# A change to a kernel

A Trainium2 kernel in Tile. Each change is traced through the code before it is run; then its result is given, and at the end why.

## The inputs

From the reference program:

~~~python
D_MODEL = 1024
BATCH = 1
SEQ = 1024
DEPTH = 1
DEC_BATCH = 8
DEC_SEQ = 4
PAST_LEN = 2048
PAGE_SIZE = 128
HEAD_DIM = 64
MIX_WIDTH = D_MODEL
ATT_WIDTH = MIX_WIDTH // 2
CONV_DIM = MIX_WIDTH - ATT_WIDTH
N_Q_HEADS = ATT_WIDTH // HEAD_DIM
N_KV_HEADS = 2
GQA_GROUP = N_Q_HEADS // N_KV_HEADS
CONV_GROUPS = CONV_DIM // HEAD_DIM
CONV_WIDTH = 3
WINDOW = 128
BLOCK = 128
N_BUCKETS = 32
MAX_DISTANCE = 128
D_FF = 2816
D_PLE = 256
RMS_EPS = 1e-6
IN_COLS = ATT_WIDTH + 2 * N_KV_HEADS * HEAD_DIM + 3 * CONV_DIM
NEG_INF = -1e30
kernel_name = "hybrid_swa_shortconv_macaron_decoder_step"
_drawn_inputs = setup_inputs
def setup_inputs(seed: int = 0) -> dict:
    key = jax.random.key(seed)
    ks = jax.random.split(key, 32)
    f32 = jnp.float32
    def nrm(k, shape, scale):
        return jax.random.normal(k, shape, f32) * scale
    def gain(k, shape):
        return 1.0 + 0.05 * jax.random.normal(k, shape, f32)
    win = min(WINDOW, PAST_LEN)
    D = D_MODEL
    return {
        "x_prompt": nrm(ks[0], (BATCH, SEQ, D), 1.0),
        "x_sample": nrm(ks[1], (DEC_BATCH, DEC_SEQ, D), 1.0),
        "p_prompt": nrm(ks[2], (DEPTH, BATCH, SEQ, D_PLE), 1.0),
        "p_sample": nrm(ks[3], (DEPTH, DEC_BATCH, DEC_SEQ, D_PLE), 1.0),
        "cache_k": nrm(ks[4], (DEPTH, DEC_BATCH, win, N_KV_HEADS, HEAD_DIM), 1.0),
        "cache_v": nrm(ks[5], (DEPTH, DEC_BATCH, win, N_KV_HEADS, HEAD_DIM), 1.0),
        "state_conv": nrm(ks[6], (DEPTH, DEC_BATCH, CONV_WIDTH - 1, CONV_DIM), 1.0),
        "rel_bias": nrm(ks[7], (N_BUCKETS, N_Q_HEADS), 0.5),
        "g_ffn1": gain(ks[8], (DEPTH, D)),
        "w1_gate": nrm(ks[9], (DEPTH, D, D_FF), D ** -0.5),
        "w1_up": nrm(ks[10], (DEPTH, D, D_FF), D ** -0.5),
        "w1_down": nrm(ks[11], (DEPTH, D_FF, D), D_FF ** -0.5),
        "g_mix": gain(ks[12], (DEPTH, D)),
        "w_in": nrm(ks[13], (DEPTH, D, IN_COLS), D ** -0.5),
        "q_norm": gain(ks[14], (DEPTH, HEAD_DIM)),
        "k_norm": gain(ks[15], (DEPTH, HEAD_DIM)),
        "sinks": nrm(ks[16], (DEPTH, N_Q_HEADS), 1.0),
        "w_conv": nrm(ks[17], (DEPTH, CONV_WIDTH, CONV_DIM), CONV_WIDTH ** -0.5),
        "w_out": nrm(ks[18], (DEPTH, MIX_WIDTH, D), MIX_WIDTH ** -0.5),
        "g_ffn2": gain(ks[19], (DEPTH, D)),
        "w2_gate": nrm(ks[20], (DEPTH, D, D_FF), D ** -0.5),
        "w2_up": nrm(ks[21], (DEPTH, D, D_FF), D ** -0.5),
        "w2_down": nrm(ks[22], (DEPTH, D_FF, D), D_FF ** -0.5),
        "g_ple": gain(ks[23], (DEPTH, D)),
        "w_ple_gate": nrm(ks[24], (DEPTH, D, D), D ** -0.5),
        "w_ple_proj": nrm(ks[25], (DEPTH, D_PLE, D), D_PLE ** -0.5),
    }
def setup_inputs(seed=0):
    import zlib
    import numpy as np
    out = dict(_drawn_inputs(seed))
    spreads = {}
    factors = {'q_norm': 8.0, 'sinks': 8.0, 'g_ffn2': 3.669, 'g_ple': 7.761}
    for name, (base, spread) in spreads.items():
        noise = np.random.default_rng([zlib.crc32(name.encode()), seed]).standard_normal(out[name].shape)
        drawn = base * np.exp(spread * noise) if base else spread * noise
        out[name] = __import__('jax').numpy.asarray(drawn.astype(out[name].dtype))
    for name, factor in factors.items():
        out[name] = (out[name] * factor).astype(out[name].dtype)
    return out
~~~

## The kernel

This version passes the check below. Parts that the changes do not touch are left out, as marked.

~~~python
from contextlib import ExitStack
import concourse.bass as bass
import concourse.tile as tile
from concourse import mybir
from concourse._compat import with_exitstack
F32 = mybir.dt.float32
F32R = mybir.dt.float32r
I32 = mybir.dt.int32
AF = mybir.ActivationFunctionType
ALU = mybir.AluOpType
AX = mybir.AxisListType
P = 128
D = 1024
KT = 8
SEQ = 1024
NS = 32
NT = 1056
NB = 8
FF = 22
EPS = 1e-6
NEG = -1e30
CS = [0, 384, 768]
CW = [384, 384, 288]
CT = [3, 3, 3]
# ... lines 25 to 31 stand in the diff
WC = 32
GQ, GK = 44, 45
SK, SKS = 46, 54
BD = 56
BO = 64
NVEC = 66
HALF = [slice(0, 64), slice(64, 128)]
ARENA = 49152
OPAT = [
    {1: 8448, 2: 10560, 3: 12672, 5: 14784, 6: 16896, 7: 19008, 4: 21120, 0: 35776},
    {1: 23232, 2: 25344, 3: 27456, 0: 29568, 4: 29568, 7: 35776},
]
# ... lines 44 to 57 stand in the diff
URAW = [42560, 43584]
URAW2 = [6144, 7168]
MIXAT = [0, 3072, 42560]
SLOT = [21504 + 1056 * i for i in range(9)] + [46720, 47776]
WOUT2 = [21504 + 2048 * i for i in range(4)]
@with_exitstack
def tile_decoder_layer(
    ctx, tc, xT, peT, vecs, ident_d, table, onehot, w1gu, w1d, win, wout, w2gu, w2d, wpp, wpg,
    kcT, vc, stT, yT, kwpT, vwp, cvp, kwsT, vws, cvs,
):
# ... lines 68 to 71 left out
    small = ctx.enter_context(tc.tile_pool(name="small", bufs=2))
    dram = ctx.enter_context(tc.tile_pool(name="dram", bufs=1, space=bass.MemoryType.DRAM))
# ... lines 74 to 77 left out
    def at(name, o, n, dt=F32, rows=P):
        assert o + n <= ARENA
        key = (name, o, n)
        if key not in placed:
            placed[key] = nc.alloc_sbuf_tensor_at(f"{name}_a{o}", [P, n], dt, offset=base + 4 * o).ap()
        return placed[key][:rows]
    xr = at("x", 0, KT * NT).rearrange("p (k t) -> p k t", k=KT)
    X = [xr[:, k] for k in range(KT)]
# ... lines 86 to 93 left out
    def psb(pool=None):
        return (pool or mm).tile([P, 512], F32, name="ps", tag="ps")
    now = [0]
# ... lines 97 to 106 left out
        while flag not in flags:
# ... lines 108 to 110 left out
    st = {"dma": 0, "split": 0, "done": 0, "end": 0}
# ... lines 112 to 120 left out
    def split_one():
        i = st["split"]
        pump_dma()
        raw = raws.pop(i)
        hi = at("whi", unit_at(i), 1024, F32R)
        lo = at("wlo", unit_at(i) + 1024, 1024, F32R)
        nc.scalar.copy(out=hi, in_=raw)
# ... lines 128 to 136 left out
        while i not in parts:
# ... lines 138 to 140 left out
    def wdone(i):
        assert i == st["done"], (i, st)
        parts.pop(i)
        st["done"] += 1
    def tick(split=True):
        now[0] += 1
        if split and can_split():
            split_one()
        while queue and min(queue)[0] <= now[0]:
            run_first()
    def drain():
        while queue:
            run_first()
    UNIT = {}
    def add_units(name, ap, n):
        UNIT[name] = len(units)
        for i in range(n):
            units.append(ap[i])
    add_units("win", win, 18)
    add_units("wout", wout, 8)
    add_units("wpg", wpg, 8)
# ... lines 162 to 168 stand in the diff
    ones = const.tile([P, 1], F32, name="ones")
    nc.vector.memset(ones, 1.0)
    nc.scalar.dma_start(out=vec, in_=vecs)
    nc.scalar.dma_start(out=ident, in_=ident_d)
    warm = wtile("warm", shape=[P, P])
    nc.vector.memset(warm, 0.0)
    wps = psb(sm)
    for _ in range(12):
        nc.tensor.matmul(wps[:, :P], lhsT=warm, rhs=warm, start=True, stop=True)
    xnh, xnl = [None] * 3, [None] * 3
    accs = [None] * 3
    rbs = {}
    def rsqrt_chain(*parts):
# ... lines 182 to 186 left out
        for _ in range(3):
# ... lines 188 to 194 left out
        rsqrt_chain((ms, y, small.tile([P, n], F32, name="nt", tag=f"nt{n}", bufs=1 if n > 6 else 2)))
    def tiles_of(c):
        return [(i, i * P, min(P, CW[c] - i * P)) for i in range(CT[c])]
    def cols(c):
# ... lines 199 to 205 stand in the diff
            sq = wtile("sq")
            nc.scalar.activation(out=sq[:, :W], in_=X[k][:, cols(c)], func=AF.Square)
            nc.gpsimd.tensor_tensor(out=accs[c], in0=accs[c], in1=sq[:, :W], op=ALU.add)
    def xn_tiles(c):
        W = CW[c]
# ... lines 211 to 217 stand in the diff
        nc.vector.scalar_tensor_tensor(out=xnl[c][k], in0=X[k][:, cols(c)], scalar=gc, in1=xnh[c][k].bitcast(F32), op0=ALU.mult, op1=ALU.subtract)
    def rb_of(name, s):
        if name not in rbs:
            rbs[name] = slot(s, [P, NT], F32, "rb")
        return rbs[name]
    def norm_r(c, name, s, d=2):
        W = CW[c]
        def stat():
            p2 = psb(sm)
            ms = small.tile([P, 3], F32, name="pms", tag="pms")
            r = small.tile([P, 3], F32, name="pr", tag="pr")
            nc.vector.memset(ms, 1.0)
            for i, o, n in tiles_of(c):
                nc.tensor.matmul(p2[:n, i:i + 1], lhsT=accs[c][:, o:o + n], rhs=ones, start=True, stop=True)
            nf = 3 if c < 2 else 2
            nc.vector.tensor_scalar(out=ms[:, :nf], in0=p2[:, :nf], scalar1=1.0 / D, scalar2=EPS, op0=ALU.mult, op1=ALU.add)
            if nf < 3:
                nc.vector.tensor_scalar(out=ms[:NS, 2:3], in0=p2[:NS, 2:3], scalar1=1.0 / D, scalar2=EPS, op0=ALU.mult, op1=ALU.add)
            small_chain(ms, r, 3)
            p3 = psb(sm)
            for i, o, n in tiles_of(c):
                nc.tensor.matmul(p3[:, o:o + n], lhsT=r[:n, i:i + 1].broadcast_to([n, P]), rhs=ident[:n, :n], start=True, stop=True)
            nc.scalar.copy(out=rb_of(name, s)[:, cols(c)], in_=p3[:, :W])
            flags.add((name, c))
        after(d, stat)
# ... lines 243 to 259 stand in the diff
    def split(hi, lo, src, neg=False):
        if neg:
            nc.scalar.activation(out=hi, in_=src, func=AF.Identity, scale=-1.0)
            nc.vector.scalar_tensor_tensor(out=lo, in0=src, scalar=-1.0, in1=hi.bitcast(F32), op0=ALU.mult, op1=ALU.subtract)
        else:
            nc.scalar.copy(out=hi, in_=src)
            nc.vector.tensor_tensor(out=lo, in0=src, in1=hi.bitcast(F32), op=ALU.subtract)
    wn_ = [0]
    def wload(gu, j):
        r = []
        for i in range(4):
            t = at("wr", WRAW + 512 * (wn_[0] % 6), 512)
            wn_[0] += 1
            nc.sync.dma_start(out=t, in_=gu[j, i])
            r.append(t)
        return r
    def whl(base):
        return at("wh", base, 512, F32R), at("wl", base + 512, 512, F32R)
    class Weights:
        def __init__(self, gu, j):
            r = wload(gu, j)
            s = [at("ws", WS + 512 * i, 512) for i in range(4)]
            add = nc.gpsimd.tensor_tensor
            add(out=s[0], in0=r[2], in1=r[3], op=ALU.add)
            add(out=s[1], in0=s[0], in1=r[0], op=ALU.add)
            add(out=s[2], in0=r[0], in1=r[2], op=ALU.add)
            add(out=s[3], in0=s[1], in1=r[1], op=ALU.add)
            self.of = {1: r[0], 2: r[1], 3: s[3], 4: r[3], 5: s[0], 6: s[1], 7: s[2]}
            self.w = {}
        def split(self, o):
            self.w[o] = whl(WAT[o])
            split(self.w[o][0], self.w[o][1], self.of[o])
        def __getitem__(self, o):
            return self.w[o]
    def lead_weights(gu, j):
        r = wload(gu, j)
        places = [WAT[6], WAT[7], WAT[3], WS] if j % 2 else [WAT[1], WAT[2], WAT[5], WAT[4]]
        w = []
        for i in range(4):
            w.append(whl(places[i]))
            nc.scalar.copy(out=w[i][0], in_=r[i])
            nc.vector.tensor_tensor(out=w[i][1], in0=r[i], in1=w[i][0].bitcast(F32), op=ALU.subtract)
# ... lines 302 to 309 stand in the diff
    def op_pair(c, o, part, kp):
        return op_t(c, o, part, kp).rearrange("p (k t) -> p k t", k=2)
    def op_k(c, o, part, k):
        return op_t(c, o, part, k // 2)[:, HH * (k % 2):HH * (k % 2 + 1)]
# ... lines 314 to 319 stand in the diff
                ks = slice(k * P, (k + 1) * P)
                last = k == 3
                bh, bl = op_k(self.ch, o, 0, k), op_k(self.ch, o, 1, k)
                nc.tensor.matmul(ps[:, :HH], lhsT=wh[:, ks], rhs=bh, start=(start and k == 0), stop=False, skip_group_check=True)
                nc.tensor.matmul(ps[:, :HH], lhsT=wl[:, ks], rhs=bh, start=False, stop=False, skip_group_check=True)
                nc.tensor.matmul(ps[:, :HH], lhsT=wh[:, ks], rhs=bl, start=False, stop=last, skip_group_check=True)
        def step(self, o):
            if o == 1:
                self.b = psb()
            elif o == 5:
                self.c = psb()
            elif o == 2:
                self.a = psb()
            ps = self.b if o in (1, 6, 7, 4) else self.c if o in (5, 3) else self.a
            self.product(o, ps, o in (1, 5, 2))
# ... lines 335 to 340 stand in the diff
                of.step(o)
    gn = [0]
    def g_tile():
# ... lines 344 to 359 stand in the diff
            nc.scalar.activation(out=th, in_=g, func=AF.Tanh, scale=0.5)
            nc.vector.scalar_tensor_tensor(out=g, in0=th, scalar=1.0, in1=g, op0=ALU.add, op1=ALU.mult)
        def out1(self):
            nc.scalar.copy(out=self.g[:, 0], in_=self.b[:, :HH])
        def out5(self):
            pass
        def out2(self):
            nc.vector.tensor_tensor(out=self.g[:, 0], in0=self.a[:, :HH], in1=self.g[:, 0], op=ALU.add)
            self.silu(0)
        def out6(self):
            nc.scalar.copy(out=self.g[:, 1], in_=self.b[:, :HH])
        def out7(self):
            self.u = wtile("u", shape=[P, HH])
            nc.vector.tensor_copy(out=self.u, in_=self.c[:, :HH])
            nc.vector.scalar_tensor_tensor(out=self.u, in0=self.b[:, :HH], scalar=-1.0, in1=self.u, op0=ALU.mult, op1=ALU.subtract)
        def out3(self):
            nc.vector.tensor_tensor(out=self.g[:, 1], in0=self.c[:, :HH], in1=self.g[:, 1], op=ALU.add)
            self.silu(1)
# ... lines 378 to 384 stand in the diff
            blocks = [(w[2 * row], (1, 0)[h]), (w[2 * row + 1], (2, 3)[h])]
            for bi, ((wh, wl), o) in enumerate(blocks):
                for k in range(4):
                    ks = slice(k * P, (k + 1) * P)
                    bh, bl = op_k(c, o, 0, k), op_k(c, o, 1, k)
                    first, last = bi == 0 and k == 0, bi == 1 and k == 3
                    nc.tensor.matmul(ps[:, :HH], lhsT=wh[:, ks], rhs=bh, start=first, stop=False)
                    nc.tensor.matmul(ps[:, :HH], lhsT=wl[:, ks], rhs=bh, start=False, stop=False)
                    nc.tensor.matmul(ps[:, :HH], lhsT=wh[:, ks], rhs=bl, start=False, stop=last)
            return ps
        for h in range(2):
            ps = halfmm(0, h)
            th = th_tile()
            nc.scalar.activation(out=th, in_=ps[:, :HH], func=AF.Tanh, scale=0.5)
            nc.vector.scalar_tensor_tensor(out=g[:, h], in0=th, scalar=1.0, in1=ps[:, :HH], op0=ALU.add, op1=ALU.mult)
            yield
        for h in range(2):
            ps = halfmm(1, h)
            nc.vector.tensor_tensor(out=g[:, h], in0=ps[:, :HH], in1=g[:, h], op=ALU.mult)
# ... lines 404 to 422 left out
    def n_stat(c):
# ... lines 424 to 428 left out
        rows = [(0, P), (P, P), (2 * P, HH - 2 * P)]
# ... lines 430 to 448 left out
    def split_op(c, o, kp, src, neg=False):
        split(op_pair(c, o, 0, kp), op_pair(c, o, 1, kp), src, neg)
    def n_y(c, kp, g, j):
# ... lines 452 to 456 left out
        for h in range(2):
            split_op(c, ((1, 0), (2, 3))[j][h], kp, block(c, 2 * kp + 4 * j, h))
    tmp3 = lambda name: wtile(name, shape=[P, 2, HH])
    def n_t5(c, kp):
        t = tmp3("nt1")
        nc.gpsimd.tensor_tensor(out=t, in0=block(c, 2 * kp, 0), in1=block(c, 2 * kp, 1), op=ALU.subtract)
        split_op(c, 5, kp, t)
    tcell = {}
    def n_t7(c, kp):
        t = tcell[c, kp] = tmp3("nt3")
        nc.gpsimd.tensor_tensor(out=t, in0=block(c, 2 * kp, 1), in1=block(c, 2 * kp + 4, 1), op=ALU.subtract)
        split_op(c, 7, kp, t, True)
    def n_t6(c, kp):
        t = tmp3("nt2")
        nc.gpsimd.tensor_tensor(out=t, in0=tcell[c, kp], in1=block(c, 2 * kp, 0), op=ALU.subtract)
        split_op(c, 6, kp, t)
        tcell[c, kp] = t
    def n_t4(c, kp):
        t = tmp3("nt4")
        nc.gpsimd.tensor_tensor(out=t, in0=tcell[c, kp], in1=block(c, 2 * kp + 4, 0), op=ALU.add)
# ... lines 477 to 483 stand in the diff
            for _ in lead_group(lead[j], j, c, g_tile()):
                for _ in range(per):
                    if bg:
                        bg.pop(0)()
                now[0] += 1
        n1 = len(bg)
        lead[1] = lead_weights(gu, 1)
        run(0, 0, -(-n1 // 8))
        run(1, 0, -(-n1 // 8))
        while bg:
            bg.pop(0)()
        for kp in range(2):
            for f in (n_t5, n_t7, n_t6, n_t4):
                bg.append(lambda f=f, kp=kp: f(0, kp))
        for kp in range(2):
            bg.append(lambda kp=kp: n_t5(1, kp))
        run(0, 1)
        lead[2] = lead_weights(gu, 2)
        run(1, 1)
        run(2, 0)
        while bg:
            bg.pop(0)()
        run(2, 1)
        w = Weights(gu, LEAD)
        for o in OPS:
            w.split(o)
        for kp in range(2):
            for f in (n_t7, n_t6, n_t4):
                f(1, kp)
        prev = None
# ... lines 514 to 616 stand in the diff
    def bias_table():
        tb = const.tile([33, 8], F32, name="tb")
        oh = wtile("oh", shape=[33, TBL])
        nc.gpsimd.dma_start(out=tb, in_=table)
        nc.gpsimd.dma_start(out=oh, in_=onehot)
        ps = psb(sm)
        nc.tensor.matmul(ps[:8, :TBL], lhsT=tb, rhs=oh, start=True, stop=True)
        t = wtile("tbv", shape=[8, TBL])
        nc.vector.tensor_copy(out=t, in_=ps[:8, :TBL])
        nc.gpsimd.dma_start(out=tb_d, in_=t)
        flat = tb_d.rearrange("h m -> (h m)")
        nc.gpsimd.dma_start(out=rep_d, in_=flat.unsqueeze(0).broadcast_to([P, PITCH]))
    pv = peT.rearrange("p (k t) -> p k t", k=2)
    PL = 14784
    praw = [at("praw", PL + 1056 * k, 1056) for k in range(2)]
    ph = [at("peh", PL + 2112 + 1056 * k, 1056, F32R) for k in range(2)]
    pl = [at("pel", PL + 4224 + 1056 * k, 1056, F32R) for k in range(2)]
    qraw = [at("wppr", PL + 6336 + 1024 * k, 1024) for k in range(2)]
    qh = [at("wpph", PL + 8384 + 1024 * k, 1024, F32R) for k in range(2)]
    ql = [at("wppl", PL + 10432 + 1024 * k, 1024, F32R) for k in range(2)]
# ... lines 637 to 673 left out
    steps0 = chunk0_steps(G1)
    for k in range(KT):
        n_square(0, k)
    steps0.pop(0)()
# ... lines 678 to 680 left out
    while steps0:
        steps0.pop(0)()
    lw1 = lead_weights(w1gu, 0)
    for k in range(KT):
        nc.sync.dma_start(out=chunk(k, 1), in_=xin[:, k, HC:NT])
# ... lines 686 to 688 left out
    for m in range(4, 8):
        for c in range(2):
            pe_group(m, c)
    for k in range(KT):
# ... lines 693 to 720 stand in the diff
    ks = [slot(0, [P, 1056], F32R, "ks0"), slot(10, [P, 1056], F32R, "ks1")]
    kend = at("kend", 31520, 160)
    vtm = slot(1, [P, 8, P], F32, "vtm")
    vsm = at("vsm", 44864, P, rows=NS)
# ... lines 725 to 727 left out
    misc = at("misc", 31008, 512)
# ... lines 729 to 731 left out
    sst = at("sst", 14592, 64).rearrange("p (i b s) -> p i b s", i=4, b=8)
    rep_f = rep_d.rearrange("q m -> (q m)")
    rows = rep_f[127:127 + 127 * (PITCH - 1)].rearrange("(q r) -> q r", r=PITCH - 1)
    lastrow = rep_f[127 + 127 * (PITCH - 1):]
    for h in range(8):
        o = h * TBL
        nc.gpsimd.dma_start(out=bias[h // 4][:127, h % 4], in_=rows[:, o:o + 256])
# ... lines 739 to 751 left out
        W = CW[c]
        kg = wtile("kg")
        sq = wtile("ksq")
        nc.vector.tensor_tensor(out=kg[:, :W], in0=ps[:, :W], in1=rbc("nm", c), op=ALU.mult)
# ... lines 756 to 787 left out
        W = CW[c]
        vT = wtile("vT")
        nc.vector.tensor_tensor(out=vT[:, :W], in0=ps[:, :W], in1=rbc("nm", c), op=ALU.mult)
# ... lines 791 to 807 left out
        W = CW[c]
        sq = wtile("qsq")
        z = wtile("qz")
        nc.vector.tensor_tensor(out=z[:, :W], in0=ps[:, :W], in1=rbc("nm", c), op=ALU.mult)
# ... lines 812 to 841 left out
    def block_tasks(b):
        c, qo = b // 3, (b % 3) * P
        k0 = (b - 1) * P if b else 0
        kw = 256 if b else P
        bo_ = 256 - kw
        S, PT, cell = [None, None], [None, None], {}
        def split():
            qh = slot(8, [P, 4, 2, P], F32R, "qh")
            ql = at("ql", 31008, 512, F32R).rearrange("p (i q) -> p i q", i=4)
            cell["q"] = qh, ql
            for kv in range(2):
                own, other = HALF[kv], HALF[1 - kv]
                q = mix[c][own, :, qo:qo + P][:, 0:4]
                nc.scalar.copy(out=qh[own, :, kv], in_=q)
                nc.scalar.copy(out=qh[other, :, kv], in_=q)
                nc.vector.tensor_tensor(out=ql[own], in0=q, in1=qh[own, :, kv].bitcast(F32), op=ALU.subtract)
# ... lines 858 to 878 left out
        def softmax(kv):
# ... lines 880 to 885 left out
            nm = small.tile([P, 4], F32, name="nm", tag="nm")
# ... lines 887 to 913 left out
    def sample_tasks():
        S, PT = [None, None], [None, None]
        def scores(kv):
# ... lines 917 to 931 left out
            nm = small.tile([P, 1], F32, name="snm", tag="snm")
# ... lines 933 to 970 left out
        for d, fn in lst:
            after(t0 + d, fn)
    for c in range(3):
        ps = proj(U0, c)
# ... lines 975 to 978 left out
        ps = proj(U0 + 1, c)
# ... lines 980 to 997 left out
        for d, fn in lst:
# ... lines 999 to 1002 left out
    def half():
# ... lines 1004 to 1006 left out
    def proj2(u, c):
        wh, wl = wget(u)
        ps = psb()
        W = CW[c]
        for k in range(KT):
            ks = slice(k * P, (k + 1) * P)
# ... lines 1013 to 1019 left out
        W = CW[c]
# ... lines 1021 to 1092 left out
        ps = proj(UO + m, c)
# ... lines 1094 to 1098 left out
    steps0 = chunk0_steps(G2)
    lw2 = None
    order = [(m, c) for m0 in (0, 4) for c in (0, 1) for m in range(m0, m0 + 4)] + [(m, 2) for m in range(KT)]
    for m, c in order:
        if (m, c) == (0, 1):
            while st["split"] < 26:
                split_one()
            load_xm(range(5, KT))
# ... lines 1107 to 1109 left out
        tick()
        if c == 1:
            n_square(0, m)
            nc.sync.dma_start(out=xs_d[:, m, 0:HC], in_=X[m][:, 0:HC])
        if c == 2:
            n_square(1, m)
            nc.sync.dma_start(out=xs_d[:, m, HC:NT], in_=X[m][:, HC:NT])
            if steps0:
                steps0.pop(0)()
# ... lines 1119 to 1141 stand in the diff
    def ple_proj(m):
        pproj[m] = at("pp", SLOT[m % 6], NT)
        nc.sync.dma_start(out=pproj[m], in_=pp_d[:, m])
    def ple_gate(m, c):
        pgate[m, c] = proj(UG + m, c)
        tick()
    def ple(m, c):
        W = CW[c]
        psg = pgate.pop((m, c))
        th = wtile("pth")
        nc.vector.tensor_tensor(out=th[:, :W], in0=psg[:, :W], in1=rbc("np", c), op=ALU.mult)
        nc.scalar.activation(out=th[:, :W], in_=th[:, :W], func=AF.Tanh, scale=0.5)
        t = wtile("pt")
        nc.vector.scalar_tensor_tensor(out=t[:, :W], in0=th[:, :W], scalar=1.0, in1=pproj[m][:, cols(c)], op0=ALU.add, op1=ALU.mult)
        x = X[m][:, cols(c)]
        nc.vector.scalar_tensor_tensor(out=x, in0=t[:, :W], scalar=0.5, in1=x, op0=ALU.mult, op1=ALU.add)
        nc.sync.dma_start(out=yT[:, m * NT + CS[c]:m * NT + CS[c] + W], in_=x)
# ... lines 1159 to 1190 left out
def kernel(**inputs):
# ... lines 1192 to 1199 left out
    arrays["xT"] = xt.reshape(P, KT * NT)
    pall = np.concatenate([a["p_prompt"].reshape(SEQ, 256), a["p_sample"].reshape(NS, 256)])
    arrays["peT"] = pall.T.reshape(2, P, SEQ + NS).transpose(1, 0, 2).reshape(P, 2 * (SEQ + NS))
    vec = np.zeros((P, NVEC), f)
    for o, n in ((G1, "g_ffn1"), (GM, "g_mix"), (G2, "g_ffn2"), (GP, "g_ple")):
        vec[:, o:o + 8] = a[n][0].reshape(8, P).T
    vec[:, WC:WC + 12] = a["w_conv"][0].reshape(3, 4, P).transpose(2, 1, 0).reshape(P, 12)
    vec[:, GQ] = np.tile(a["q_norm"][0], 2)
    vec[:, GK] = np.tile(a["k_norm"][0], 2)
    vec[:, SK:SK + 8] = a["sinks"][0][None]
    vec[:, SKS:SKS + 2] = np.repeat(a["sinks"][0].reshape(2, 4).T, NS, axis=0)
    row = np.arange(P)
    vec[:, BD:BD + 8] = np.where((row[:, None] // 4) % 8 == np.arange(8)[None], 0.0, NEG)
    vec[:, BO:BO + 2] = row[:, None] // 64 == np.arange(2)[None]
    arrays["vecs"] = vec
    arrays["ident"] = np.eye(P, dtype=f)
    arrays["table"] = np.concatenate([a["rel_bias"], np.full((1, 8), NEG, f)])
    arrays["onehot"] = _onehot()
    def ffn_in(g, u):
# ... lines 1219 to 1225 stand in the diff
    heads = [np.concatenate([w[:, i * 64:(i + 1) * 64], w[:, (i + 4) * 64:(i + 5) * 64]], axis=1) for i in range(4)]
    order = [w[:, 512:640], w[:, 640:768], *heads]
    for i in range(4):
        order += [w[:, o + i * P:o + (i + 1) * P] for o in (1280, 1792, 768)]
    arrays["win"] = _cols(np.concatenate(order, axis=1))
    w = a["w_out"][0]
    rows = [w[h * 64:(h + 1) * 64] for i in range(4) for h in (i, i + 4)] + [w[512:]]
    arrays["wout"] = _cols(np.concatenate(rows))
    arrays["w2gu"] = ffn_in("w2_gate", "w2_up")
    arrays["w2d"] = ffn_out("w2_down")
    arrays["wpp"] = a["w_ple_proj"][0].reshape(2, P, D)
    arrays["wpg"] = _cols(a["w_ple_gate"][0])
    arrays["kcT"] = a["cache_k"][0].reshape(NB, P, P).transpose(2, 0, 1).reshape(P, NB * P)
    arrays["vc"] = a["cache_v"][0].reshape(NB, P, P).transpose(1, 0, 2).reshape(P, NB * P)
    arrays["stT"] = a["state_conv"][0].reshape(NB, 2, 4, P).transpose(3, 2, 0, 1).reshape(P, 64)
    arrays = {f"in_{k}_dram": np.ascontiguousarray(v) for k, v in arrays.items()}
    nc = _bacc.Bacc("TRN2", target_bir_lowering=False, num_devices=1)
    args = [nc.dram_tensor(n, v.shape, F32, kind="ExternalInput").ap() for n, v in arrays.items()]
    outs = [(P, KT * (SEQ + NS)), (P, P), (P, P), (P, 4, 2), (P, NB, P), (NB, P, P), (P, 4, 16)]
    args += [nc.dram_tensor(f"out_{i}_dram", s, F32, kind="ExternalOutput").ap() for i, s in enumerate(outs)]
# ... lines 1246 to 1260 left out
~~~

## The check

Each version is built for the chip and then run in the instruction-level simulator with its race detector on. The run must end, and the outputs must be finite and agree with the reference within bounds. A version can fail by a data race, a semaphore race, a deadlock, NaN or inf, wrong values, a read of memory that it has not written, or a refusal by the build. The simulator fills memory that was never written with NaN and refuses most reads of bytes that still belong to an earlier tile. Tile gives a tile its slot at its first write; tiles of one tag take their slots in the order in which the code first writes them, while other ready work may be reordered; a deadlock over slots is found when the kernel is built.

## Change 1, to the kernel above

~~~diff
--- before.py
+++ after.py
@@ -25,7 +25,6 @@
 HC = 528
 HH = 264
 LEAD = 3
-HT = 11
 TBL = 383
 PITCH = 8 * TBL
 G1, GM, G2, GP = 0, 8, 16, 24
@@ -44,14 +43,29 @@
 WAT = {5: 31680, 4: 32704, 6: 33728, 7: 34752, 1: 37888, 2: 38912, 3: 39936}
 WS = 40960
 WRAW = 43008
-GAT, NG = 46080, 3
-THAT = 47664
-HAT = [8448, 16896, 25344]
-DWAT = [40960, 31680]
-STAGE = [35904 + 384 * i for i in range(13)] + [45184 + 384 * i for i in range(9)]
+GAT, NG = 46080, 5
+THAT = 48720
+PAIRS = 11
+UNITS = (1, 2, 3, 5, 6, 7, 4)
+PAIRAT = [
+    {1: 8448, 5: 9504, 2: 10560, 6: 11616, 3: 12672, 4: 13728, 7: 14784},
+    {1: 15840, 5: 16896, 7: 17952, 2: 19008, 6: 20064, 3: 21120, 4: 22176},
+    {1: 23232, 5: 24288, 2: 25344, 6: 26400, 7: 27456, 3: 28512, 4: 29568},
+    {1: 30624, 5: 35776, 7: 36832, 2: 44800, 6: 45856, 3: 46912, 4: 47968},
+]
+DWAT = {5: 31680, 4: 32704, 6: 33728, 7: 34752, 1: 37888, 2: 38656, 3: 39424}
+DWS = 40960
+DRAW = 42496
+FRAG = [1056 * k + 528 for k in (0, 4, 1, 5, 2, 6, 3)]
+FRAG10 = [44800, 35776, 36304, 36832, 37360, 30624, 31152]
+FLUSH = [
+    (0, 0, 1), (1, 0, 2), (2, 0, 3), (3, 0, 3), (0, 1, 4), (1, 2, 5), (2, 3, 6), (3, 3, 6), (0, 4, 7),
+    (1, 5, 8), (2, 6, 9), (3, 6, 9), (0, 7, 10), (1, 8, 11), (2, 9, 11), (3, 9, 11), (0, 10, 11),
+]
+KORD = (1, 5, 2, 6, 3, 7, 0, 4)
 XNAT = [
-    [35904 + 768 * k for k in range(6)] + [45184, 45952],
     [8448 + 768 * k for k in range(8)],
+    [38976, 35904, 45184, 37440, 39744, 36672, 45952, 38208],
     [16896 + 576 * k for k in range(8)],
 ]
 UAT = [40512, 14848, 31680, 33728]
@@ -162,7 +176,8 @@
     xin = xT.rearrange("p (k t) -> p k t", k=KT)
     xs_d = dram.tile([P, KT, NT], F32, name="xs_d")
     xm_d = dram.tile([P, KT, NT], F32, name="xm_d")
-    hd = dram.tile([FF, P, NT], F32, name="hd")
+    hd = dram.tile([4, P, NT], F32, name="hd")
+    hop = dram.tile([PAIRS, 7, P, NT], F32, name="hop")
     pp_d = dram.tile([P, KT, NT], F32, name="pp_d")
     vec = const.tile([P, NVEC], F32, name="vec")
     ident = const.tile([P, P], F32, name="ident")
@@ -199,7 +214,7 @@
         return slice(CS[c], CS[c] + CW[c])
     def square(c, k):
         W = CW[c]
-        if k == 0:
+        if k == KORD[0]:
             accs[c] = at("acc", SLOT[10] + CS[c], W)
             nc.scalar.activation(out=accs[c], in_=X[k][:, cols(c)], func=AF.Square)
         else:
@@ -211,7 +226,7 @@
         xnh[c] = [at("xnh", o, W, F32R) for o in XNAT[c]]
         xnl[c] = [at("xnl", o + W, W, F32R) for o in XNAT[c]]
     def prep(c, k, g):
-        if k == 0:
+        if k == KORD[0]:
             xn_tiles(c)
         gc = vec[:, g + k:g + k + 1]
         nc.scalar.activation(out=xnh[c][k], in_=X[k][:, cols(c)], func=AF.Identity, scale=gc)
@@ -243,17 +258,17 @@
     def rbc(name, c):
         need((name, c))
         return rbs[name][:, CS[c]:CS[c] + CW[c]]
-    def mm_group(ps, W, pairs, before=None):
+    def mm_group(ps, W, pairs):
         n = len(pairs)
         for k, (wh, wl, xh, xl) in enumerate(pairs):
             nc.tensor.matmul(ps[:, :W], lhsT=wh, rhs=xh, start=(k == 0), stop=False)
             nc.tensor.matmul(ps[:, :W], lhsT=wl, rhs=xh, start=False, stop=False)
             nc.tensor.matmul(ps[:, :W], lhsT=wh, rhs=xl, start=False, stop=(k == n - 1))
-    def proj(u, c, mid=None):
+    def proj(u, c):
         wh, wl = wget(u)
         ps = psb()
         W = CW[c]
-        pairs = [(wh[:, k * P:(k + 1) * P], wl[:, k * P:(k + 1) * P], xnh[c][k], xnl[c][k]) for k in range(KT)]
+        pairs = [(wh[:, k * P:(k + 1) * P], wl[:, k * P:(k + 1) * P], xnh[c][k], xnl[c][k]) for k in KORD]
         mm_group(ps, W, pairs)
         return ps
     OPS = (1, 5, 2, 6, 7, 3, 4)
@@ -302,8 +317,8 @@
         return w
     def op_at(c, o):
         if c == 1 and o in (5, 6):
-            k0 = 4 * (o - 5)
-            return [[(k0 + 2 * part + kp) * NT for kp in range(2)] for part in range(2)]
+            k0 = 2 * (o - 5)
+            return [[(k0 + part + 4 * kp) * NT for kp in range(2)] for part in range(2)]
         return [[OPAT[c][o] + 1056 * part + 528 * kp for kp in range(2)] for part in range(2)]
     def op_t(c, o, part, kp):
         return at(f"b{'hl'[part]}{o}_{c}", op_at(c, o)[part][kp], 2 * HH, F32R)
@@ -314,6 +329,7 @@
     class Quad:
         def __init__(self, w, c):
             self.w, self.ch, self.follow = w, c, None
+            self.then = {}
         def product(self, o, ps, start):
             wh, wl = self.w[o]
             for k in range(4):
@@ -335,6 +351,12 @@
             getattr(self, f"out{o}")()
             if self.follow:
                 self.follow.split(o)
+            for fn in self.then.get(o, ()):
+                fn()
+            for _ in range(2):
+                if hops:
+                    hops.pop(0)()
+    hops = []
     def segment(q, p):
         for o, of in ((1, q), (5, q), (7, p), (2, q), (6, q), (3, p), (4, p)):
             if of:
@@ -344,16 +366,60 @@
         t = at("g", GAT + 528 * (gn[0] % NG), 528).rearrange("p (i t) -> p i t", i=2)
         gn[0] += 1
         return t
-    tn = [0]
     def th_tile():
-        t = at("th", THAT + HH * (tn[0] % 2), HH)
-        tn[0] += 1
+        t = at("th", THAT, HH)
         return t
+    def hop_frag(frags, i, o, n, name):
+        return at(name, frags[i] + o, n, F32R)
+    def hop_steps(pr, c, src, frags):
+        cell = {}
+        sub, add = ALU.subtract, ALU.add
+        pool = nc.gpsimd.tensor_tensor
+        def t1():
+            e, o = cell["s"] = src()
+            cell["a"], cell["b"] = tmp3("hta"), tmp3("htb")
+            pool(out=cell["a"][:, 0], in0=e[:, 0], in1=e[:, 1], op=sub)
+            pool(out=cell["b"][:, 0], in0=e[:, 1], in1=o[:, 1], op=sub)
+        def t2():
+            e, o = cell["s"]
+            pool(out=cell["a"][:, 1], in0=cell["b"][:, 0], in1=e[:, 0], op=sub)
+            pool(out=cell["b"][:, 1], in0=cell["a"][:, 1], in1=o[:, 0], op=add)
+        e0 = [hop_frag(frags, 0, HH * part, HH, "sge") for part in range(2)]
+        two = [[hop_frag(frags, 1 + 2 * i + part, 0, HC, "sg") for part in range(2)] for i in range(3)]
+        v2 = lambda t: t.rearrange("p (i t) -> p i t", i=2)
+        def dst(u, n, part):
+            o = part * HC + c * HH
+            return hop[pr, u:u + n, :, o:o + HH].rearrange("u p t -> p u t")
+        def store(i):
+            for part in range(2):
+                nc.sync.dma_start(out=dst(1 + 2 * i, 2, part), in_=v2(two[i][part]).bitcast(F32))
+        def store_e():
+            for part in range(2):
+                nc.sync.dma_start(out=hop[pr, 0, :, part * HC + c * HH:part * HC + (c + 1) * HH], in_=e0[part].bitcast(F32))
+        return [
+            t1, t2,
+            lambda: split(e0[0], e0[1], cell["s"][0][:, 0]),
+            lambda: split(v2(two[0][0]), v2(two[0][1]), cell["s"][1]),
+            store_e,
+            lambda: split(v2(two[1][0]), v2(two[1][1]), cell["a"]),
+            lambda: store(0),
+            lambda: split(v2(two[2][0]), v2(two[2][1]), cell["b"], True),
+            lambda: store(1),
+            lambda: store(2),
+        ]
+    gs = {}
+    def from_ring(pr, c):
+        return lambda: (gs.pop((2 * pr, c)), gs.pop((2 * pr + 1, c)))
+    def from_hd(pr, c):
+        t = [tmp3("hd0"), tmp3("hd1")]
+        for i in range(2):
+            nc.sync.dma_start(out=t[i].rearrange("p i t -> p (i t)"), in_=hd[2 * pr + i, :, c * HC:(c + 1) * HC])
+        return lambda: t
     class GateUp(Quad):
         def __init__(self, w, j, c):
             super().__init__(w, c)
             self.j = j
-            self.g = g_tile()
+            self.g = gs[j, c] = g_tile()
         def silu(self, i):
             th = th_tile()
             g = self.g[:, i]
@@ -378,7 +444,8 @@
             nc.gpsimd.tensor_tensor(out=self.g[:, 1], in0=self.g[:, 1], in1=self.u, op=ALU.mult)
         def out4(self):
             nc.vector.scalar_tensor_tensor(out=self.g[:, 0], in0=self.b[:, :HH], scalar=-1.0, in1=self.g[:, 0], op0=ALU.mult, op1=ALU.mult)
-            nc.sync.dma_start(out=hd[self.j, :, self.ch * HC:(self.ch + 1) * HC], in_=self.g.rearrange("p i t -> p (i t)"))
+            if self.j < 4:
+                nc.sync.dma_start(out=hd[self.j, :, self.ch * HC:(self.ch + 1) * HC], in_=self.g.rearrange("p i t -> p (i t)"))
     def lead_group(w, j, c, g):
         def halfmm(row, h):
             ps = psb()
@@ -477,7 +544,7 @@
         split_op(c, 4, kp, t, True)
     def chunk0_steps(g):
         return [lambda: n_stat(0)] + [lambda kp=kp, j=j: n_y(0, kp, g, j) for j in range(2) for kp in range(2)]
-    def gate_up(gu, g, lw, steps, before_end):
+    def gate_up(gu, g, lw, steps, down):
         lead = {0: lw}
         bg = list(steps)
         def run(j, c, per=1):
@@ -514,103 +581,134 @@
         for j in range(LEAD, FF):
             for c in range(2):
                 q = GateUp(w, j, c)
-                if c and j + 1 < FF:
-                    q.follow = w = Weights(gu, j + 1)
+                if c:
+                    q.follow = w = Weights(gu, j + 1) if j + 1 < FF else down.weights(0)
+                assert not hops
+                if j >= 6 and j % 2 == 0:
+                    hops.extend(hop_steps(j // 2 - 1, c, from_ring(j // 2 - 1, c), FRAG))
+                elif j in (5, 7):
+                    hops.extend(hop_steps((j - 5) // 2, c, from_hd((j - 5) // 2, c), FRAG))
+                if j == FF - 1:
+                    down.first(q)
                 segment(q, prev)
                 prev = q
-                before_end(j, c)
-        segment(None, prev)
-    def h_hi(c, q):
-        return at("hh", HAT[c] + 2 * q * CW[c], CW[c], F32R)
-    def h_lo(c, q):
-        return at("hl", HAT[c] + (2 * q + 1) * CW[c], CW[c], F32R)
-    def h_raw(c, q):
-        return at("hr", HAT[c] + (2 * q + 1) * CW[c], CW[c])
-    def h_load(q, c, t):
-        nc.sync.dma_start(out=t, in_=hd[q, :, CS[c]:CS[c] + CW[c]])
-    def h_split(c, q, t):
-        hi, lo = h_hi(c, q), h_lo(c, q)
-        nc.scalar.copy(out=hi, in_=t)
-        nc.vector.tensor_tensor(out=lo, in0=t, in1=hi.bitcast(F32), op=ALU.subtract)
-    class DownProj:
+                if j == 8 and c == 1 and gu is w1gu:
+                    bias_table()
+        return prev
+    dn_ = [0]
+    class DownWeights(Weights):
+        def __init__(self, dn, row, p0, p1):
+            n = self.n = (p1 - p0) * P
+            r = []
+            for i in range(4):
+                t = at("dr", DRAW + 384 * (dn_[0] % 6), 384)[:, :n]
+                dn_[0] += 1
+                nc.sync.dma_start(out=t, in_=dn[row, i, :, p0 * P:p1 * P])
+                r.append(t)
+            s = [at("dws", DWS + 384 * i, 384)[:, :n] for i in range(4)]
+            add = nc.gpsimd.tensor_tensor
+            add(out=s[0], in0=r[2], in1=r[3], op=ALU.add)
+            add(out=s[1], in0=s[0], in1=r[0], op=ALU.add)
+            add(out=s[2], in0=r[0], in1=r[2], op=ALU.add)
+            add(out=s[3], in0=s[1], in1=r[1], op=ALU.add)
+            self.of = {1: r[0], 2: r[1], 3: s[3], 4: r[3], 5: s[0], 6: s[1], 7: s[2]}
+            self.w = {}
+        def split(self, o):
+            b = DWAT[o]
+            self.w[o] = at("vh", b, 384, F32R)[:, :self.n], at("vl", b + 384, 384, F32R)[:, :self.n]
+            split(self.w[o][0], self.w[o][1], self.of[o])
+    def unit(pr, o, dt=F32R):
+        return at("pair", PAIRAT[pr % 4][o], NT, dt)
+    class DownQuad(Quad):
+        def __init__(self, w, c, flush, done):
+            super().__init__(w, c)
+            self.row, self.p0, self.p1 = flush
+            self.done = done
+        def product(self, o, ps, start):
+            wh, wl = self.w[o]
+            n = self.p1 - self.p0
+            for i in range(n):
+                ks = slice(i * P, (i + 1) * P)
+                u = unit(self.p0 + i, o)
+                bh, bl = (u[:, part * HC + self.ch * HH:part * HC + (self.ch + 1) * HH] for part in range(2))
+                nc.tensor.matmul(ps[:, :HH], lhsT=wh[:, ks], rhs=bh, start=(start and i == 0), stop=False, skip_group_check=True)
+                nc.tensor.matmul(ps[:, :HH], lhsT=wl[:, ks], rhs=bh, start=False, stop=False, skip_group_check=True)
+                nc.tensor.matmul(ps[:, :HH], lhsT=wh[:, ks], rhs=bl, start=False, stop=(i == n - 1), skip_group_check=True)
+        def put(self, ps, up, h):
+            o = self.ch * HC + h * HH
+            x = X[self.row + 4 * up][:, o:o + HH]
+            nc.vector.scalar_tensor_tensor(out=x, in0=ps[:, :HH], scalar=(0.25, -0.25)[up], in1=x, op0=ALU.mult, op1=ALU.add)
+        def out1(self):
+            self.put(self.b, 0, 0)
+        def out5(self):
+            pass
+        def out2(self):
+            self.put(self.a, 0, 0)
+        def out6(self):
+            self.put(self.b, 0, 1)
+        def out7(self):
+            self.put(self.b, 1, 1)
+            self.put(self.c, 1, 1)
+        def out3(self):
+            self.put(self.c, 0, 1)
+        def out4(self):
+            self.put(self.b, 1, 0)
+            now[0] += 1
+            if self.done:
+                self.done()
+    class Down:
         def __init__(self, dn, src, hook):
             self.dn, self.src, self.hook = dn, src, hook
-            self.w = {}
-            self.pre = {}
-        def wload(self, i):
-            half, m = divmod(i, KT)
-            o = DWAT[i % 2]
-            hi, lo = at("dwh", o, HT * P, F32R), at("dwl", o + HT * P, HT * P, F32R)
-            raw = at("dwr", o + 2 * HT * P, HT * P)
-            nc.sync.dma_start(out=raw, in_=self.dn[half, m])
-            nc.scalar.copy(out=hi, in_=raw)
-            nc.vector.tensor_tensor(out=lo, in0=raw, in1=hi.bitcast(F32), op=ALU.subtract)
-            self.w[i] = (hi, lo)
-        def early(self, j, c):
-            if j == FF - 3 and c == 1:
-                for q in range(10):
-                    o = q * NT + HC if q < 8 else THAT + 2 * HH + 384 * (q - 8)
-                    self.pre[q] = at("hr", o, CW[0])
-                    h_load(q, 0, self.pre[q])
-            if j == FF - 1 and c == 0:
-                self.wload(0)
-            if j == FF - 1 and c == 1:
-                for q in range(10):
-                    h_split(0, q, self.pre[q])
-                h_load(10, 0, h_raw(0, 10))
-                h_split(0, 10, h_raw(0, 10))
-        def inplace(self, c):
-            for q in range(HT):
-                t = h_raw(c, q)
-                h_load(q, c, t)
-                h_split(c, q, t)
-        def load_x(self, m):
-            nc.sync.dma_start(out=X[m], in_=self.src[:, m])
-        def stage(self, c):
-            self.pre = {}
-            for q in range(HT):
-                t = at("hr", STAGE[q + (HT if c == 1 else 0)], CW[0])[:, :CW[c]]
-                h_load(HT + q, c, t)
-                self.pre[c, q] = t
-        def staged(self, c):
-            for q in range(HT):
-                h_split(c, q, self.pre[c, q])
-        def group(self, i, c):
-            wh, wl = self.w[i]
-            m = i % KT
-            ps = psb()
-            W = CW[c]
-            pairs = [(wh[:, q * P:(q + 1) * P], wl[:, q * P:(q + 1) * P], h_hi(c, q), h_lo(c, q)) for q in range(HT)]
-            mm_group(ps, W, pairs)
-            x = X[m][:, cols(c)]
-            nc.vector.scalar_tensor_tensor(out=x, in0=ps[:, :W], scalar=0.25, in1=x, op0=ALU.mult, op1=ALU.add)
-            tick()
-        def run(self):
-            self.inplace(1)
-            self.load_x(0)
-            self.load_x(1)
-            self.wload(1)
-            self.inplace(2)
-            for m in range(2, KT):
-                self.load_x(m)
-            pre = {}
-            for i in range(2 * KT):
-                for c in range(3):
-                    self.group(i, c)
-                    if i == KT - 1:
-                        self.pre = pre[c]
-                        self.staged(c)
-                        if c == 0:
-                            self.stage(2)
-                            pre[2] = self.pre
-                    if i >= KT:
-                        self.hook(i - KT, c)
-                if i + 2 < 2 * KT:
-                    self.wload(i + 2)
-                if i == 2:
-                    for c in (0, 1):
-                        self.stage(c)
-                        pre[c] = self.pre
+        def weights(self, i):
+            return DownWeights(self.dn, *FLUSH[i])
+        def load(self, pr, *ops):
+            for o in ops:
+                nc.gpsimd.dma_start(out=unit(pr, o), in_=hop[pr, UNITS.index(o)])
+        def load_x(self, *rows):
+            for m in rows:
+                nc.sync.dma_start(out=X[m], in_=self.src[:, m])
+        def first(self, q):
+            ld = self.load
+            if q.ch == 0:
+                q.then = {
+                    1: [lambda: ld(0, 1, 5)], 5: [lambda: ld(0, 7), lambda: ld(1, 1)], 2: [lambda: ld(0, 2, 6)],
+                    6: [lambda: ld(1, 5, 7)], 7: [lambda: ld(1, 2, 6)], 3: [lambda: ld(0, 3, 4)], 4: [lambda: ld(1, 3, 4)],
+                }
+            else:
+                q.then = {
+                    5: [lambda: self.load_x(0, 4)], 3: [lambda: self.load_x(1, 5), lambda: ld(2, 1, 5, 2, 6)],
+                    4: [lambda: ld(2, 7, 3, 4), lambda: self.load_x(2, 6, 3, 7)],
+                }
+        def run(self, prev):
+            w = prev.follow
+            last_use = {}
+            for i, (row, p0, p1) in enumerate(FLUSH):
+                for pr in range(p0, p1):
+                    last_use[pr] = i
+            last_row = {f[0]: i for i, f in enumerate(FLUSH)}
+            for i, f in enumerate(FLUSH):
+                nxt = None
+                for c in range(2):
+                    if c and i + 1 < len(FLUSH):
+                        nxt = self.weights(i + 1)
+                    done = (lambda r=f[0], c=c: self.hook(r, c)) if last_row[f[0]] == i else None
+                    q = DownQuad(w, c, f, done)
+                    if c:
+                        q.follow = nxt
+                        for pr in range(f[1], f[2]):
+                            if last_use[pr] == i and pr + 4 < PAIRS:
+                                for o in UNITS:
+                                    q.then.setdefault(o, []).append(lambda pr=pr, o=o: self.load(pr + 4, o))
+                    if i in (1, 2) and c == 0:
+                        hops.extend(hop_steps(10, i - 1, from_ring(10, i - 1), FRAG10))
+                    segment(q, prev)
+                    prev = q
+                    if i == 2 and c:
+                        while hops:
+                            hops.pop(0)()
+                        self.load(3, 1, 5, 7, 2, 6, 3, 4)
+                w = nxt
+            segment(None, prev)
     tb_d = dram.tile([8, TBL], F32, name="tb_d")
     rep_d = dram.tile([P, PITCH], F32, name="rep_d")
     bs_d = dram.tile([P, 2, 132], F32, name="bs_d")
@@ -693,28 +791,33 @@
         n_square(1, k)
     def chunk1_steps(g):
         return [lambda: n_stat(1)] + [lambda kp=kp, j=j: n_y(1, kp, g, j) for j in range(2) for kp in range(2)]
-    def mid_hook(m, c):
-        square(c, m)
-        if c == 0:
-            prep(0, m, GM)
-        if c == 2:
-            nc.sync.dma_start(out=xm_d[:, m], in_=X[m])
-        if m == 6 and c == 2:
-            st["end"] = 2
-        if m == KT - 1:
-            norm_r(c, "nm", 9, 4 if c < 2 else 2)
-            if c:
-                prep(c, m, GM)
-            if c < 2:
-                for k in range(KT - 1):
-                    prep(c + 1, k, GM)
-    dp = DownProj(w1d, xin, mid_hook)
-    def at_end(j, c):
-        if j == 8 and c == 1:
-            bias_table()
-        dp.early(j, c)
-    gate_up(w1gu, G1, lw1, chunk1_steps(G1), at_end)
-    dp.run()
+    def norm_hook(g, name, end, xm):
+        def hook(r, ch):
+            rows = (r, r + 4)
+            for m in rows:
+                for c in ((0,), (1, 2))[ch]:
+                    square(c, m)
+                if ch == (r == 1):
+                    prep(0, m, g)
+                if ch:
+                    if xm:
+                        nc.sync.dma_start(out=xm_d[:, m], in_=X[m])
+                    if r in (1, 2):
+                        prep(1, m, g)
+            if r == 3 and ch == 1:
+                st["end"] = end
+            if r == 0:
+                if ch == 0:
+                    norm_r(0, name, 9, 1)
+                else:
+                    for c in (1, 2):
+                        norm_r(c, name, 9, c + 1)
+                        for k in KORD:
+                            if c == 2 or k % 4 in (0, 3):
+                                prep(c, k, g)
+        return hook
+    dp = Down(w1d, xin, norm_hook(GM, "nm", 2, True))
+    dp.run(gate_up(w1gu, G1, lw1, chunk1_steps(G1), dp))
     st["end"] = 26
     mix = [at("mix", MIXAT[c], KT * CW[c]).rearrange("p (k w) -> p k w", k=KT) for c in range(3)]
     U0 = UNIT["win"]
@@ -1119,23 +1222,9 @@
             if m == 4:
                 lw2 = lead_weights(w2gu, 0)
     drain()
-    def ple_hook(m, c):
-        square(c, m)
-        if c == 0:
-            prep(0, m, GP)
-        if m == 6 and c == 2:
-            st["end"] = 28
-        if m == KT - 1:
-            norm_r(c, "np", 9, 4 if c < 2 else 2)
-            if c:
-                prep(c, m, GP)
-            if c < 2:
-                for k in range(KT - 1):
-                    prep(c + 1, k, GP)
     rbs.clear()
-    dp = DownProj(w2d, xs_d, ple_hook)
-    gate_up(w2gu, G2, lw2, chunk1_steps(G2), dp.early)
-    dp.run()
+    dp = Down(w2d, xs_d, norm_hook(GP, "np", 28, False))
+    dp.run(gate_up(w2gu, G2, lw2, chunk1_steps(G2), dp))
     st["end"] = 34
     UG = UNIT["wpg"]
     pgate, pproj = {}, {}
@@ -1219,7 +1308,8 @@
         both = np.stack([_cols(a[g][0]), _cols(a[u][0])], axis=1)
         return both.reshape(FF, 2, P, 2, 512).transpose(0, 1, 3, 2, 4).reshape(FF, 4, P, 512)
     def ffn_out(d):
-        return a[d][0].reshape(2, HT, P, KT, P).transpose(0, 3, 2, 1, 4).reshape(2, KT, P, HT * P)
+        t = a[d][0].reshape(PAIRS, 2, P, 2, 4, P)
+        return t.transpose(4, 3, 1, 2, 0, 5).reshape(4, 4, P, PAIRS * P)
     arrays["w1gu"] = ffn_in("w1_gate", "w1_up")
     arrays["w1d"] = ffn_out("w1_down")
     w = a["w_in"][0]
~~~

### Trace

1. The diff, in order.
- Constants: HT, HAT, STAGE go. NG is 5 (ring 46080..48720), THAT 48720 with one buffer, and PAIRAT, DWAT, DWS, DRAW, FRAG, FRAG10, FLUSH, KORD are new. XNAT chunks 0 and 1 move.
- DRAM: hd has 4 rows; hop is [11,7,P,1056].
- square, prep, proj: the first row is KORD[0]=1.
- op_at: chunk 1 operands 5 and 6 take X rows {0,4,1,5} and {2,6,3,7}.
- Quad gets `then` and a shared hops list; hop_steps builds down-projection operands.
- gate_up returns prev; DownProj becomes DownWeights, DownQuad, Down (17 flushes).
- norm_hook replaces both hooks; ffn_out is repacked.

2. Is the algebra the same? gate_up uses op1=B11, op2=B21, op3=B22, 5=B11-B12, 7=-(B12-B22), 6=(B12-B22)-B11, 4=-(t6+B21). hop_steps: a[0]=e0-e1, b[0]=e1-o1, a[1]=b0-e0, b[1]=a1+o0, with b split under `True`. UNITS is (1,2,3,5,6,7,4): e0 goes to index 0, o to 1 and 2, a to 3 and 4 (5,6), b to 5 and 6 (7,4). All match.

3. Outputs. C11 is M1 (out1 from b) plus M2 (out2 from a). C12 is b at out6 plus c after 3. GateUp forms up as -(b+c) in out7 and -b in out4; `put` uses -0.25 for up=1. At out7, c holds only M5, since 7 precedes 3 in `segment`. The signs and the old 0.25 agree.

4. Weights: reshape (11,2,128,2,4,128), transpose (4,3,1,2,0,5) gives row, up, q, p, pair, column: index i=2*up+q, contraction second, as in ffn_in. `dn[row, i, :, p0 * P:p1 * P]` is at most 384 columns. FLUSH covers 0..11 for each row: row 0 by 0-1,1-4,4-7,7-10,10-11; row 1 by 0-2,2-5,5-8,8-11; rows 2 and 3 by 0-3,3-6,6-9,9-11.

5. Does the g ring lose a live tile? In the first `gate_up` call the index is 2j+c, six lead tiles coming first. At (6,0), hops read (4,0)=8, slot 3, and (5,0)=10, slot 0; q is 12, slot 2. Ten hops pop two per step over seven steps, so they end in that segment. (6,1)=13 takes slot 3 afterwards. (5,1) finishes its 7,3,4 in segment (6,0), before the (6,1) hops read it. At j=20 the pattern repeats. In that call pair 10 uses indices 40..43, slots 0..3 (46080..48192), untouched until Down flushes 1 and 2. The first segment has four steps, but no hops run at j=3, so `assert not hops` holds.

6. hd: only j 0..3 are stored; from_hd reads pairs 0 and 1 at j=5 and 7, after (3,1) ended in segment (4,0). The lead_group store of rows 0..2 lies in left-out lines.

7. FRAG sits in X upper halves, X[k]+528 for k=0,4,1,5,2,6,3. Chunk 1's 5 and 6 use lower halves, 528 words. Raw chunk 1 was consumed by n_t4(1,1) before j=3; hops start at j=5. Disjoint.

8. First pair loads. At (21,0): after op 1 (8448..10560) come pair 0 units 1 and 5, exactly that range; after 5 (14784..16896), pair 0 unit 7 and pair 1 unit 1; after 2, 10560..12672; after 6, 16896..19008; after 7, 19008..21120; after 3, 12672..14784; after 4, 21120..23232. At (21,1): load_x(0,4) after op 5; pair 2 units 1,5,2,6 (23232..27456) at step 3, when ops 1 and 2 of chunk 1 are dead; the rest (27456..30624) after 4. The first X put, row 0, follows load_x(0,4); row 1 loads one segment before flush 1.

9. Does any later load overwrite a live pair? Unit o of pair pr+4 is queued after step o of the last flush, chunk 1. Pair 0 last at flush 3, pair 1 at 4, pair 2 at 5, pair 3 at 7, pair 6 at 11 (bringing 10, needed at 13). Each replacement precedes its use. Pair 3 loads at the end of i=2, c=1, over ring slots and FRAG10; `while hops` has emptied the list, and flush 4 is its first reader.

10. Down weights. DWAT[2]=38656..39424 overlaps WAT[1] and WAT[2], both dead at step 2; DWAT[3]=39424..40192 overlaps WAT[2], WAT[3], dead at step 3. DWS ends at 42496, DRAW at 44800, where FRAG10[0] starts. Six raw slots, four per set: a set's last splits (7,3,4) occur in the next flush's c=0 segment, before the following constructor at c=1.

11. Hook timing. Row 1 finishes at flush 13. acc at 47776..48832 overlaps slot 3, whose pair 7 died in segment (13,0); the hook runs in (13,1). prep(0,1) waits for ch=1, when pair 8 in slot 0 is dead, so XNAT[0] 8448..14592 is free. prep(1) of 1,5,2,6 lands in 35904..37440 and 45184..46720, dead slot 3. Rows 0,3,4,7 (37440..40512) overlap DWAT and are deferred to r=0, ch=1, the last out4. XNAT[2] 16896..21504 is slot 1, dead then. rb starts at 46720, where k=6 ends. xn_tiles is called at k=1 first for each chunk.

12. Operand legality. Stores bitcast to F32 on sync; loads into F32R units are on gpsimd, and the Trainium skill's DMA page ties casting, a float32r destination included, to the GpSimd queue. Pool operations touch SBUF only. PSUM outputs are 264 columns, inside one bank.

13. New wtile names hd0, hd1, hta, htb, 2112 bytes each. Do they fit and not deadlock? wtile's tag and bufs are in left-out lines. With a shared tag four tiles are live in t1; three slots would jam, four would not, since u comes after hd0's last reads at step 5. The total cannot be formed. The same holds for left-out lines using 47664..49152 during the lead groups.

14. Weights for the next phase: no tick runs in Down, yet proj's wget loops `while i not in parts` after `st["end"] = 26`; its body is left out.

15. No printed line fails. The riskiest new access is prep(0,1) into slot 0, closed by `if ch == (r == 1)`. Residual risk is the wtile ring and its space. The forecast is a pass.

Verdict before the run: it passes the check (chance of passing: 75 in 100).

### Result

The version passed the check. It also gave the right result on a Trainium2 chip.

## Why change 1 passed

A near version read memory that it had not written, or went out of bounds:

~~~text
RuntimeError: Attempt to read data for sbuf tensor pair_a12672_6131 (id: 285) accessed memory that's potentially conflicting with
  - xnl_a12672_8549 (line 96, id: 338)
~~~

From that version to this one:

~~~diff
--- before.py
+++ after.py
@@ -690,5 +690,5 @@
                 nxt = None
                 for c in range(2):
-                    if c == 0 and i + 1 < len(FLUSH):
+                    if c and i + 1 < len(FLUSH):
                         nxt = self.weights(i + 1)
                     done = (lambda r=f[0], c=c: self.hook(r, c)) if last_row[f[0]] == i else None
@@ -798,7 +798,7 @@
                 for c in ((0,), (1, 2))[ch]:
                     square(c, m)
-                if ch == 0:
+                if ch == (r == 1):
                     prep(0, m, g)
-                else:
+                if ch:
                     if xm:
                         nc.sync.dma_start(out=xm_d[:, m], in_=X[m])
~~~

The tightest place is the hand-over of `PAIRAT` slot 0 to the `XNAT[0]` tiles. Row 1 finishes first, at `(1, 8, 11)`, the last flush to read pair 8, which sits in slot 0 (8448..15840). `segment` delays operands 7, 3 and 4 by one segment, so chunk 1 of that flush still reads units 7, 3 and 4 of pair 8 after chunk 0's `out4` has called the hook.

The near version had `if ch == 0:`. Its hook called `prep(0, 5, g)` in that chunk-0 call. That tile starts at 8448 + 768·5 = 12288, and its low half at 12288 + 384 = 12672, exactly where unit 3 starts (`3: 12672`). The message names that pair: the refused read is of `pair_a12672_6131`, against `xnl_a12672_8549`.

`if ch == (r == 1):` moves row 1's `prep` to the chunk-1 hook, which runs after that chunk's `product(4)`, when no read of pair 8 is left. Rows 2, 3 and 0 finish later and may keep chunk 0. `if ch:` replaces `else:`, so the stores and chunk 1's `prep` stay on the chunk-1 call. The other hunk mends a different fault, which the message does not report: with `if c == 0` the next `DownWeights` rewrote the `DWS` sums before steps 7 and 3 of the waiting set had split them.

The deciding rule is from the code and the message: bytes may be renamed only after the last read in the code's order.

The trace in hindsight. The forecast was right. Step 11 decided it: "prep(0,1) waits for ch=1, when pair 8 in slot 0 is dead", and step 15 names that line.

Step 1 lists `DWAT` among the new names; the diff shows that it existed and was redefined, which changes nothing later. Step 8 has a slip: "row 1 loads one segment before flush 1". `load_x(1, 5)` runs at step 3 of segment (0,0), and flush 1 opens with segment (1,0), two segments later. It is harmless.

Steps 6, 13 and 14 rested on left-out lines: the lead rows' store to `hd`, the tag and buffers of `wtile`, and `wget` after `st["end"] = 26`. The pass settles these for the build and the simulator, and the chip gave the right result too.

To carry over. When a hand-placed buffer is reused from a completion hook in a skewed loop, list the operand steps of the other chunk that still run after the hook is called, and compare their addresses with the new tiles, both halves included.
